# A change to a kernel

A Trainium2 kernel in Tile. Each change is traced through the code before it is run; then its result is given, and at the end why.

## The inputs

From the reference program:

~~~python
D_MODEL = 1024
BATCH = 1
SEQ = 1024
DEPTH = 2
GRID_W = 64
CTX_LEN = 256
HEAD_DIM = 64
RWKV_HEADS = 6
GQA_Q_HEADS = 6
GQA_KV_HEADS = 2
GQA_REP = GQA_Q_HEADS // GQA_KV_HEADS
NA_HEADS = 4
RWKV_W = RWKV_HEADS * HEAD_DIM
GQA_W = GQA_Q_HEADS * HEAD_DIM
GQA_KV_W = GQA_KV_HEADS * HEAD_DIM
NA_W = NA_HEADS * HEAD_DIM
D_MIX = RWKV_W + GQA_W + NA_W
DECAY_RANK = 32
ICLR_RANK = 32
RWKV_CONV_W = 3 * RWKV_W + 2 * DECAY_RANK + 2 * ICLR_RANK
RWKV_SPLIT = (RWKV_W, 2 * RWKV_W, 3 * RWKV_W, 3 * RWKV_W + 2 * DECAY_RANK)
_SPLIT_SIZES = (RWKV_CONV_W, RWKV_W, GQA_W, GQA_KV_W, GQA_KV_W, GQA_W, NA_W, NA_W, NA_W, NA_W)
D_IN = sum(_SPLIT_SIZES)
SPLIT_POINTS = tuple(int(s) for s in np.cumsum(_SPLIT_SIZES)[:-1])
Q_BLOCK = 128
NA_WIN_ROWS = 8
NA_WIN_COLS = 16
ROPE_THETA = 10000.0
DEEPNORM_ALPHA = (2 * DEPTH) ** 0.25
DEEPNORM_BETA = (8 * DEPTH) ** -0.25
LN_EPS = 1e-5
RMS_EPS = 1e-6
GN_EPS = 64e-5
kernel_name = 'hymba_style_rwkv7_gqa_natten_dit'
def setup_inputs(seed: int = 0) -> dict:
    key = jax.random.key(seed)
    ks = jax.random.split(key, 24)
    def n(k, shape):
        return jax.random.normal(k, shape, jnp.float32)
    inv_d = D_MODEL ** -0.5
    return {
        'x': n(ks[0], (BATCH, SEQ, D_MODEL)),
        'c': n(ks[1], (BATCH, D_MODEL)),
        'ctx': n(ks[2], (BATCH, CTX_LEN, D_MODEL)),
        'c_ctx': n(ks[3], (D_MODEL,)),
        'w_mod': n(ks[4], (DEPTH, D_MODEL, 3 * D_MODEL)) * (0.5 * inv_d),
        'b_mod': 0.01 * n(ks[5], (DEPTH, 3 * D_MODEL)),
        'w_in': n(ks[6], (DEPTH, D_MODEL, D_IN)) * inv_d,
        'w_out': n(ks[7], (DEPTH, D_MIX, D_MODEL)) * (DEEPNORM_BETA * D_MIX ** -0.5),
        'rwkv_conv': jnp.array([0.25, 0.5, 0.25], jnp.float32)[None, :, None]
                     + 0.05 * n(ks[8], (DEPTH, 3, RWKV_CONV_W)),
        'decay_w0': n(ks[9], (DEPTH, 2, RWKV_W)),
        'decay_w2': 0.1 * n(ks[10], (DEPTH, 2, DECAY_RANK, RWKV_W)),
        'iclr_a0': 0.5 * n(ks[11], (DEPTH, 2, RWKV_W)),
        'iclr_a2': 0.1 * n(ks[12], (DEPTH, 2, ICLR_RANK, RWKV_W)),
        'rwkv_k_k': 0.85 + 0.05 * n(ks[13], (DEPTH, RWKV_W)),
        'rwkv_k_a': 1.0 + 0.05 * n(ks[14], (DEPTH, RWKV_W)),
        'rwkv_r_k': 0.1 * n(ks[15], (DEPTH, RWKV_HEADS, HEAD_DIM)),
        'rwkv_gn_g': 1.0 + 0.05 * n(ks[16], (DEPTH, RWKV_W)),
        'rwkv_gn_b': 0.01 * n(ks[17], (DEPTH, RWKV_W)),
        'gqa_q_norm': 1.0 + 0.05 * n(ks[18], (DEPTH, HEAD_DIM)),
        'gqa_k_norm': 1.0 + 0.05 * n(ks[19], (DEPTH, HEAD_DIM)),
        'na_rpb': 0.1 * n(ks[20], (DEPTH, NA_HEADS, 2 * NA_WIN_ROWS - 1, 2 * NA_WIN_COLS - 1)),
        'ln_g': 1.0 + 0.05 * n(ks[21], (DEPTH, D_MODEL)),
        'ln_b': 0.01 * n(ks[22], (DEPTH, D_MODEL)),
    }
def setup_inputs(seed=0):
    import zlib
    import numpy as np
    out = dict(_drawn_inputs(seed))
    spreads = {}
    factors = {'ctx': 8.0,
     'c_ctx': 5.728,
     'b_mod': 8.0,
     'decay_w2': 8.0,
     'iclr_a0': 3.971,
     'iclr_a2': 4.967,
     'rwkv_k_k': 29.394,
     'rwkv_k_a': 8.0,
     'rwkv_r_k': 2.894,
     'rwkv_gn_g': 8.0,
     'rwkv_gn_b': 64.0,
     'gqa_q_norm': 8.0,
     'gqa_k_norm': 8.0,
     'na_rpb': 64.0,
     'ln_b': 3.888}
    for name, (base, spread) in spreads.items():
        noise = np.random.default_rng([zlib.crc32(name.encode()), seed]).standard_normal(out[name].shape)
        drawn = base * np.exp(spread * noise) if base else spread * noise
        out[name] = __import__('jax').numpy.asarray(drawn.astype(out[name].dtype))
    for name, factor in factors.items():
        out[name] = (out[name] * factor).astype(out[name].dtype)
    return out
~~~

## The kernel

This version passes the check below. Parts that the changes do not touch are left out, as marked.

~~~python
from contextlib import ExitStack
import numpy as np
import concourse.bass as bass
import concourse.tile as tile
from concourse import mybir
F32 = mybir.dt.float32
F32R = mybir.dt.float32r
AF = mybir.ActivationFunctionType
ALU = mybir.AluOpType
AX = mybir.AxisListType
PSUM = bass.MemoryType.PSUM
DRAM = bass.MemoryType.DRAM
D = 1024
T = 1280
TC = 256
TL = 1024
DEPTH = 2
# ... lines 18 to 27 left out
M_R, M_K, M_V, M_DA, M_RG = (0, 1, 2), (3, 4, 5), (6, 7, 8), 9, (10, 11, 12)
M_AQ, M_AK, M_AV, M_AG = (13, 14, 15), 16, 17, (18, 19, 20)
M_NQ, M_NK, M_NV, M_NG = (21, 22), (23, 24), (25, 26), (27, 28)
PC_W, PC_KK, PC_KA, PC_RK, PC_GG, PC_GB, PC_A0, PC_QN, PC_KN, PC_LG, PC_LB, NPC = (
    0, 30, 33, 36, 39, 42, 45, 51, 52, 53, 61, 69)
def body(tc, a):
    nc = tc.nc
    st = ExitStack()
    const = st.enter_context(tc.tile_pool(name="const", bufs=1))
# ... lines 37 to 44 left out
    pp = const.tile([128, DEPTH, NPC], F32, tag="pp", name="pp")
# ... lines 46 to 84 left out
    def mod_steps(groups, pool, psum, rowp, **kw):
        new = lambda: psum.tile([128, 512], F32, tag="pm", name="pm")
# ... lines 87 to 89 left out
        for i, (l, g, k) in enumerate(todo):
            if k == 0:
                pm = new()
# ... lines 93 to 101 left out
    gate_d = dt_("gate_d", [8, 128, T])
# ... lines 103 to 114 left out
    with tc.tile_pool(name="zt", bufs=1) as ztp:
# ... lines 116 to 119 left out
    def open_h(l):
        s1 = ExitStack()
        hp = s1.enter_context(tc.tile_pool(name=f"h{l}", bufs=1, side="right", reuse_waits="tile"))
# ... lines 123 to 132 left out
        eng.tensor_tensor(out=hlo[:, :, sl], in0=tmp, in1=hhi[:, :, sl], op=ALU.subtract)
    def layer_proj(l, hd, lay, mid):
        last = l == DEPTH - 1
        s1, hhi, hlo = hd
        sw = ExitStack()
        wps = [sw.enter_context(tc.tile_pool(name=f"w{l}", bufs=2, reuse_waits="tile"))]
        s2 = ExitStack()
        sp = s2.enter_context(tc.tile_pool(name=f"s{l}", bufs=2, reuse_waits="tile"))
        lay.update(lowrank(l, const, s2.enter_context(tc.tile_pool(name=f"aw{l}", bufs=1, reuse_waits="tile"))))
        aw = lay["aw"]
        op_ = s1.enter_context(tc.tile_pool(name=f"o{l}", bufs=2, side="right", reuse_waits="tile"))
# ... lines 144 to 164 left out
        def proj(m, evac, blocks=(0, 1, 2)):
# ... lines 166 to 168 left out
        def conv_raw():
# ... lines 170 to 172 left out
            def ev(b, ps):
                t0, n = GAP[b]
                nc.scalar.copy(raw[:, 1 + t0:1 + t0 + n], ps)
            return raw, ev
        def conv(m, raw, tag, blocks=(0, 1, 2)):
            o = sp.tile([128, 1281], F32, tag=tag, name=tag)
            c0, c1 = (0, 1281) if 0 in blocks else (257, 1281)
            w = [pp[:, l, PC_W + 10 * i + m:PC_W + 10 * i + m + 1] for i in range(3)]
            nc.vector.tensor_scalar(out=o[:, c0:c1], in0=raw[:, c0 + 1:c1 + 1], scalar1=w[1], scalar2=None, op0=ALU.mult)
            nc.vector.scalar_tensor_tensor(out=o[:, c0:c1], in0=raw[:, c0:c1], scalar=w[0], in1=o[:, c0:c1], op0=ALU.mult, op1=ALU.add)
            nc.vector.scalar_tensor_tensor(out=o[:, c0:c1], in0=raw[:, c0 + 2:c1 + 2], scalar=w[2], in1=o[:, c0:c1], op0=ALU.mult, op1=ALU.add)
            return o
        def conv_proj(m, tag, blocks=(0, 1, 2)):
            raw, ev = conv_raw()
            proj(m, ev, blocks)
            return conv(m, raw, tag, blocks)
        def spill(dst, src, blocks=(0, 1, 2)):
            if 0 in blocks:
                nc.sync.dma_start(out=dst[:, 0:TC], in_=src[:, 0:TC])
            nc.sync.dma_start(out=dst[:, TC:T], in_=src[:, 257:1281])
        blks = (1, 2) if last else (0, 1, 2)
# ... lines 194 to 202 left out
        for i in range(4):
# ... lines 204 to 206 left out
            if i < 2:
                d = sp.tile([98, T], F32R, tag="v", name="zstk")
                nc.vector.memset(stg[96:98, :], 1.0)
                nc.scalar.copy(d, stg[0:98, :])
            else:
                d = sp.tile([96, T], F32R, tag=f"astk{i}", name="astk", bufs=1)
                astk.append(d)
                nc.scalar.copy(d, stg[0:96, :])
            nc.vector.tensor_tensor(out=d[64:96, :], in0=stg[64:96, :], in1=d[64:96, :], op=ALU.subtract)
            if i < 2:
                nc.gpsimd.dma_start(out=zs_d[i], in_=d)
        for c in range(3):
            k = conv_proj(M_K[c], "k") if c else conv(M_K[0], first[1][2][0], "k")
            kkh = sp.tile([128, 1281], F32, tag="kkh", name="kkh", bufs=1)
            nc.scalar.activation(out=kkh, in_=k, func=AF.Square, scale=pp[:, l, PC_KK + c:PC_KK + c + 1])
            r = conv_proj(M_R[c], "r", blks)
            spill(rw_d[0, c], r, blks)
# ... lines 224 to 232 left out
            nc.vector.scalar_tensor_tensor(out=rv, in0=k, scalar=pp[:, l, PC_KK + c:PC_KK + c + 1], in1=rv, op0=ALU.mult, op1=ALU.mult)
# ... lines 234 to 236 left out
            for b in allb:
# ... lines 238 to 244 left out
                for d in range(2):
                    ps = pq.tile([128, 512], F32, tag="pq", name="psa")
                    nc.tensor.matmul(out=ps[:, :n], lhsT=aw[d][0:96, 128 * c:128 * c + 128], rhs=astk[d][:, u0:u0 + n], start=True, stop=True)
                    th = sp.tile([128, 512], F32, tag=f"th{d}", name="th")
                    nc.scalar.activation(out=th[:, :n], in_=ps[:, :n], func=AF.Tanh, scale=0.5, bias=dp[:, l, 6 + 3 * d + c:7 + 3 * d + c])
                    kd = sp.tile([128, 512], F32, tag=f"kd{d}", name="kd")
                    nc.gpsimd.tensor_tensor(out=kd[:, :n], in0=th[:, :n], in1=p2[:, :n], op=ALU.mult)
                    nc.gpsimd.tensor_tensor(out=kd[:, :n], in0=kd[:, :n], in1=p1[:, :n], op=ALU.add)
                    nc.vector.scalar_tensor_tensor(out=th[:, :n], in0=th[:, :n], scalar=1.0, in1=kkh[:, t0:t0 + n], op0=ALU.add, op1=ALU.mult)
                    nc.sync.dma_start(out=rw_d[2 + d, c, :, u0:u0 + n], in_=kd[:, :n])
                    nc.sync.dma_start(out=rw_d[4 + d, c, :, u0:u0 + n], in_=th[:, :n])
                    kds.append(kd)
                if b in blks:
                    nc.gpsimd.tensor_tensor(out=p1[:, :n], in0=kds[0][:, :n], in1=kds[1][:, :n], op=ALU.add)
                    nc.vector.scalar_tensor_tensor(out=p1[:, :n], in0=r[:, t0:t0 + n], scalar=pp[:, l, PC_RK + c:PC_RK + c + 1], in1=p1[:, :n], op0=ALU.mult, op1=ALU.mult)
                    bonus.append((b, p1))
            v = conv_proj(M_V[c], "v")
            for g in range(3):
                tts = range(4 * g, min(4 * g + 4, 10))
                pt = pq.tile([128, 4, 128], F32, tag="pq", name="pt")
                for j, tt in enumerate(tts):
                    c0 = 128 * tt + (1 if tt >= 2 else 0)
# ... lines 267 to 269 left out
                nc.scalar.copy(vt[:, :n, :], pt[:, :n, :])
# ... lines 271 to 280 left out
        s2.close()
        s3 = ExitStack()
        sp = s3.enter_context(tc.tile_pool(name=f"t{l}", bufs=2, reuse_waits="tile"))
        rope = []
        def qk_proj(m, gcol, e, sc, dst, blocks):
            raw = sp.tile([128, T], F32, tag="qr", name="qr")
            sq = sp.tile([128, T], F32, tag="sq", name="sq")
            lo = 0 if 0 in blocks else TC
# ... lines 289 to 292 left out
            proj(m, ev, blocks)
            for b in blocks:
# ... lines 295 to 310 left out
            nc.vector.tensor_tensor(out=raw[:, TC:], in0=raw[:, TC:], in1=rot, op=ALU.add)
            nc.sync.dma_start(out=dst[:, lo:], in_=raw[:, lo:])
        def n_proj(m, scale, dst, blocks):
# ... lines 314 to 318 left out
            proj(m, ev, blocks)
        def g_proj(m, dst, blocks):
            def ev(b, ps):
                t0, n = BLK[b]
                o = op_.tile([128, 512], F32, tag="o", name="o")
                nc.scalar.activation(out=o[:, :n], in_=ps, func=AF.Tanh, scale=0.5)
                nc.vector.scalar_tensor_tensor(out=o[:, :n], in0=o[:, :n], scalar=1.0, in1=ps, op0=ALU.add, op1=ALU.mult)
                nc.sync.dma_start(out=dst[:, t0:t0 + n], in_=o[:, :n])
            proj(m, ev, blocks)
        def pair(dst, i):
            return dst[2 * i:2 * i + 2].rearrange("h d t -> (h d) t")
        qk_proj(M_AK, pp[:, l, PC_KN:PC_KN + 1], 1, 1.0 / 64, pair(k_d, 0), allb)
        qk_proj(M_AQ[0], pp[:, l, PC_QN:PC_QN + 1], 0, 1.0, pair(q_d, 0), blks)
        wvh = sp.tile([128, KT, 384], F32R, tag="wvh", name="wvh", bufs=1)
        wvl = sp.tile([128, KT, 384], F32R, tag="wvl", name="wvl", bufs=1)
        for g in range(4):
            wf = wps[-1].tile([128, 2, 384], F32, tag="wf", name="wf", bufs=1)
            nc.sync.dma_start(out=wf, in_=a["wv"][l, :, 2 * g:2 * g + 2])
            nc.scalar.copy(wvh[:, 2 * g:2 * g + 2], wf)
            nc.gpsimd.tensor_tensor(out=wvl[:, 2 * g:2 * g + 2], in0=wf, in1=wvh[:, 2 * g:2 * g + 2], op=ALU.subtract)
        for i in (1, 2):
            qk_proj(M_AQ[i], pp[:, l, PC_QN:PC_QN + 1], 0, 1.0, pair(q_d, i), blks)
        for tt in range(10):
            tsl = slice(128 * tt, 128 * tt + 128)
            ps = pj.tile([128, 384], F32, tag="pj", name="pv")
            for k in range(KT):
                nc.tensor.matmul(out=ps, lhsT=hhi[:, k, tsl], rhs=wvh[:, k], start=(k == 0), stop=False)
                nc.tensor.matmul(out=ps, lhsT=hhi[:, k, tsl], rhs=wvl[:, k], start=False, stop=False)
                nc.tensor.matmul(out=ps, lhsT=hlo[:, k, tsl], rhs=wvh[:, k], start=False, stop=(k == KT - 1))
            o = op_.tile([128, 384], F32, tag="o", name="ov")
            nc.scalar.copy(o, ps)
            nc.sync.dma_start(out=v_d[tt], in_=o)
        s3.close()
        sw.close()
        sq_.close()
        mid()
        wps.append(s1.enter_context(tc.tile_pool(name=f"v{l}", bufs=2, side="right", reuse_waits="tile")))
        for i, m in enumerate(M_NK):
            n_proj(m, 1.0, pair(k_d, 1 + i), allb)
        for i, m in enumerate(M_NQ):
            n_proj(m, 0.125, pair(q_d, 3 + i), blks)
        for i, m in enumerate(M_RG + M_AG + M_NG):
            g_proj(m, gate_d[i], blks)
        s1.close()
    def h_first(hd):
        with ExitStack() as es:
            wp = es.enter_context(tc.tile_pool(name="wm", bufs=16, reuse_waits="tile"))
            xp = es.enter_context(tc.tile_pool(name="xs", bufs=4, reuse_waits="tile"))
            pm = es.enter_context(tc.tile_pool(name="pm", bufs=2, space=PSUM))
            wts = list(mod_steps(((0, 1), (0, 0)), wp, pm, lambda: xp.tile([128, 512], F32, tag="ro", name="ro", bufs=2)))
            for b in range(5):
                x = xp.tile([128, KT, 256], F32, tag="x", name="x")
# ... lines 371 to 376 left out
    def lowrank(l, pool, apool):
        zw = [pool.tile([98, 384], F32R, tag=f"zw{d}", name=f"zw{d}") for d in range(2)]
        aw = [apool.tile([96, 384], F32R, tag=f"aw{d}", name=f"aw{d}") for d in range(2)]
        with tc.tile_pool(name=f"lr{l}", bufs=2) as lp:
            for dst, src, w0 in ((zw, "w2", 1), (aw, "a2", 0)):
                for d in range(2):
# ... lines 383 to 386 left out
                    nc.vector.tensor_tensor(out=dst[d][32:64, :], in0=s[32:64, :], in1=dst[d][32:64, :], op=ALU.subtract)
                    if w0:
                        for j in range(2):
                            nc.sync.dma_start(out=s[96 + j:97 + j, :], in_=a["w0"][l, d:d + 1])
                        nc.vector.tensor_copy(dst[d][96:98, :], s[96:98, :])
                        nc.vector.tensor_tensor(out=dst[d][96:98, :], in0=s[96:98, :], in1=dst[d][96:98, :], op=ALU.subtract)
# ... lines 393 to 396 left out
    NW = T // 128
# ... lines 398 to 401 left out
    def rwkv(l, lay):
        last = l == DEPTH - 1
        es = ExitStack()
        rp = es.enter_context(tc.tile_pool(name=f"rw{l}", bufs=1, reuse_waits="tile"))
        r2 = es.enter_context(tc.tile_pool(name=f"rx{l}", bufs=1, reuse_waits="tile"))
        pb = es.enter_context(tc.tile_pool(name=f"pb{l}", bufs=1, space=PSUM))
# ... lines 408 to 418 stand in the diff
        msk = rp.tile([128, 2, 64], F32, tag="msk", name="msk")
        nc.sync.dma_start(out=msk, in_=a["msk"])
        omk = rp.tile([128, 32], F32, tag="omk", name="omk")
        nc.sync.dma_start(out=omk, in_=a["omk"])
        mkl = rp.tile([128, 32], F32, tag="mkl", name="mkl")
        for d in range(2):
            for q in QSA[d]:
                nc.vector.tensor_copy(mkl[q:q + 32], msk[q:q + 32, d, 0:32])
        NG = 4
        G = [rp.tile([128, 4, 3, 2, 128], F32, tag=f"G{i}", name=f"G{i}") for i in range(NG)]
        for g in G:
            for p in range(2):
                o = slice(64 * p, 64 * p + 64)
                nc.vector.tensor_copy(g[o, :, :, p, 64:128],
                                      ident[o, 64 * p:64 * p + 64].unsqueeze(1).unsqueeze(1).to_broadcast([64, 4, 3, 64]))
                if last:
# ... lines 435 to 440 left out
        prep = {}
        pend = []
        def wave_pre(w):
            dc = r2.tile([128, 2, 4, 3], F32, tag="dc", name="dc", bufs=4)
            prep[w] = dict(dc=dc, d=[])
            for d in range(2):
                t0 = 128 * wave_block(w, d)
                need_r = not (last and t0 < TC)
                ld = {}
                for nm, ix in (("r", 0), ("kk", 1), ("kd", 2 + d), ("bd", 4 + d)):
                    if nm == "r" and not need_r:
                        continue
                    t = r2.tile([128, 3, 128], F32, tag="ld" + nm, name="ld" + nm, bufs=2 if nm in ("r", "kk") else 1)
                    nc.sync.dma_start(out=t, in_=rw_d[ix, :, :, t0:t0 + 128].rearrange("c p t -> p c t"))
                    ld[nm] = t
                ps = pa.tile([128, 384], F32, tag="pp", name="psz")
                zs = r2.tile([98, 128], F32R, tag="zs", name="zs", bufs=2)
                nc.gpsimd.dma_start(out=zs, in_=zs_d[d, :, t0:t0 + 128])
# ... lines 459 to 465 stand in the diff
                lp = r2.tile([128, 3, 4, 33], F32, tag="lp", name="lp", bufs=2)
                iv = r2.tile([128, 3, 4, 32], F32, tag="iv", name="iv")
                o = 1 - d
                nc.gpsimd.memset(lp[:, :, :, 32 * d:32 * d + 1], 1.0)
                nc.scalar.activation(out=lp[:, :, :, o:o + 32], in_=cu, func=AF.Exp, scale=-0.5 * EM05)
                nc.scalar.activation(out=iv, in_=cu, func=AF.Exp, scale=0.5 * EM05)
                nc.vector.tensor_copy(dc[:, d], lp[:, :, :, 32 * o:32 * o + 1].rearrange("p c j o -> p (j o) c"))
                kb = r2.tile([128, 3, 4, 64], F32, tag="kb", name="kb", bufs=2)
                v4 = lambda t: t.rearrange("p c (j t) -> p c j t", t=32)
                nc.vector.tensor_tensor(out=kb[:, :, :, 32 * d:32 * d + 32], in0=v4(ld["kd"]), in1=iv, op=ALU.mult)
                nc.gpsimd.tensor_tensor(out=kb[:, :, :, 32 - 32 * d:64 - 32 * d], in0=v4(ld["bd"]), in1=iv, op=ALU.mult)
                nc.vector.tensor_tensor(out=v4(ld["kk"]), in0=v4(ld["kk"]), in1=lp[:, :, :, d:d + 32], op=ALU.mult)
                if need_r:
                    nc.gpsimd.tensor_tensor(out=v4(ld["r"]), in0=v4(ld["r"]), in1=lp[:, :, :, o:o + 32], op=ALU.mult)
                prep[w]["d"].append((kb, ld["kk"], ld.get("r")))
        def wave_low(w):
            ps = pa.tile([128, 4, 3, 32], F32, tag="pp", name="psl")
            for d in range(2):
                kb, kk, _ = prep[w]["d"][d]
                for j in range(4):
                    for c in range(3):
                        for p in range(2):
                            q = QSA[d][p]
                            rs_ = slice(64 * p, 64 * p + 64)
                            nc.tensor.matmul(out=ps[q:q + 32, j, c, :], lhsT=kb[rs_, c, j, 32 - 32 * d:64 - 32 * d], rhs=kk[rs_, c, 32 * j:32 * j + 32],
                                             start=True, stop=True, tile_position=(64 * p, q))
            low = r2.tile([128, 4, 3, 32], F32, tag="low", name="low")
            nc.vector.tensor_tensor(out=low, in0=ps, in1=mkl.unsqueeze(1).unsqueeze(1).to_broadcast([128, 4, 3, 32]), op=ALU.mult)
            nc.sync.dma_start(out=ls_d[w % 2], in_=low)
            prep[w]["low"] = low
            for d in range(2):
                for p in range(2):
                    q = QSA[d][p]
                    for b in range(2):
                        ln = 64 * d + 24 * (1 - p) + 12 * b
                        nc.sync.dma_start(out=lin[ln:ln + 12], in_=ls_d[w % 2, q + 16 * b:q + 16 * b + 16, :, :, 16 * b:16 * b + 16].rearrange("i j c t -> (j c) i t"))
        def wave_fill(w):
            prep[w]["g"] = []
            for d in range(2):
                kb, kk, r = prep[w]["d"][d]
                g = G[(2 * w + d) % NG]
                for p in range(2):
                    rs_ = slice(64 * p, 64 * p + 64)
                    gv = g[rs_, :, :, p, :].rearrange("q j c f -> q c j f")
                    nc.vector.tensor_copy(gv[:, :, :, 0:32], kk[rs_].rearrange("p c (j t) -> p c j t", t=32))
                    if r is not None:
                        nc.scalar.copy(gv[:, :, :, 32:64], r[rs_].rearrange("p c (j t) -> p c j t", t=32))
                prep[w]["g"].append(g)
        def wave_gram(w):
            for d in range(2):
                g, kb = prep[w]["g"][d], prep[w]["d"][d][0]
                for j in range(4):
                    gt = pa.tile([128, 3, 128], F32, tag="pp", name="gt")
                    for c in range(3):
                        for p in range(2):
                            rs_ = slice(64 * p, 64 * p + 64)
# ... lines 522 to 535 stand in the diff
            e = r2.tile([128, 16, 16], F32, tag="e", name="e")
            nc.gpsimd.memset(e, 0.0)
            nc.gpsimd.memset(e.rearrange("p i t -> p (i t)")[:, 0:256:17], 1.0)
            tmp_ = r2.tile([128, 64], F32, tag="tmp", name="tmp")
            for j in range(15):
                n = 15 - j
                tmp = tmp_[:, 0:n * (j + 1)].rearrange("p (n k) -> p n k", k=j + 1)
                nc.vector.tensor_tensor(out=tmp, in0=nn[:, j + 1:, j:j + 1].to_broadcast([128, n, j + 1]),
                                        in1=e[:, j:j + 1, :j + 1].to_broadcast([128, n, j + 1]), op=ALU.mult)
                nc.vector.tensor_tensor(out=e[:, j + 1:, :j + 1], in0=e[:, j + 1:, :j + 1], in1=tmp, op=ALU.subtract)
            et = r2.tile([128, 16, 16], F32, tag="et", name="et")
# ... lines 547 to 551 left out
                        ln = 64 * d + 24 * (1 - p) + 12 * b
                        for ix, src in ((d, e), (1 - d, et)):
                            nc.sync.dma_start(
                                out=inv_d[w % 2, ix, q + 16 * b:q + 16 * b + 16, :, 16 * b:16 * b + 16].rearrange("i c t -> c i t"),
                                in_=src[ln:ln + 12])
            di = []
            for ix in range(2):
# ... lines 559 to 580 stand in the diff
            gs, dc, tt = pr["g"], pr["dc"], pr["tt"]
            yst = None
            if not (last and w < 2):
                yst = r2.tile([128, 4, 3, 64], F32, tag="yst", name="yst")
            for j in range(4):
                s = 4 * w + j
                x, xn = X[s % NX], X[(s + 1) % NX]
# ... lines 588 to 601 left out
                for f in pend:
                    f()
                pend.clear()
                rsb = r2.tile([128, 3, 64], F32, tag="rsb", name="rsb")
                nc.scalar.copy(rsb, rs)
                for c in range(3):
                    for d in range(2):
                        for p in range(2):
                            q = QSA[d][p]
                            nc.tensor.matmul(out=sa[q:q + 32, c, :], lhsT=tt[q:q + 32, jc[d], c, :], rhs=rsb[q:q + 32, c, :],
                                             start=True, stop=True, tile_position=(q, q))
                for d in range(2):
                    for p in range(2):
                        q = QSA[d][p]
                        eng = nc.scalar.copy if d == 0 else nc.vector.tensor_copy
                        eng(x[q:q + 32, d, :, p, :], sa[q:q + 32])
# ... lines 618 to 622 left out
                if s < 4 * NW - 1:
                    for p in range(2):
                        o = slice(64 * p, 64 * p + 64)
                        nc.vector.tensor_tensor(out=xn[o, :, :, p, :], in0=z[o], in1=dcj(dc[o, 0, j], j), op=ALU.mult)
                if yst is not None:
                    pend.append(lambda j=j, x=x, jc=jc: out_step(w, j, x, jc, gs, yst))
            for f in pend:
                f()
            pend.clear()
        def out_step(w, j, x, jc, gs, yst):
# ... lines 633 to 638 left out
            nc.scalar.copy(yst[:, j], y)
            if j == 3:
                for d in range(2):
                    for p in range(2):
                        q = QSA[d][p]
                        nc.sync.dma_start(out=y_d[d, 128 * w:128 * w + 128, :][:, 192 * p:192 * p + 192].rearrange("(j t) f -> t j f", t=32),
# ... lines 645 to 677 stand in the diff
            for j in range(4):
                st_ = (7 if b < 2 else 47) - 4 * b - j
                nc.sync.dma_start(out=hv(yb)[32 * j:32 * j + 32], in_=y_d[1, 32 * st_:32 * st_ + 32, :])
# ... lines 681 to 687 stand in the diff
            nc.scalar.activation(out=yb, in_=y, func=AF.Square)
            nc.vector.tensor_reduce(out=sm[:, 1], in_=yb, op=ALU.add, axis=AX.X)
            nc.vector.tensor_scalar(out=sm[:, 1], in0=sm[:, 1], scalar1=1.0 / 64, scalar2=GN_EPS, op0=ALU.mult, op1=ALU.add)
# ... lines 691 to 697 stand in the diff
                nc.scalar.activation(out=y.rearrange("p (c e) v -> p c (e v)", e=2)[:, c], in_=ps[:, c], func=AF.Identity,
                                     scale=pp[:, l, PC_GG + c:PC_GG + c + 1], bias=pp[:, l, PC_GB + c:PC_GB + c + 1])
            ybc = y.rearrange("p (c e) v -> p c (e v)", e=2)
# ... lines 701 to 706 stand in the diff
        es = ExitStack()
        kw = dict(side="right", reuse_waits="tile")
        ap1 = es.enter_context(tc.tile_pool(name=f"at{l}", bufs=1, **kw))
        ap2 = es.enter_context(tc.tile_pool(name=f"au{l}", bufs=2, **kw))
        pst = es.enter_context(tc.tile_pool(name=f"pst{l}", bufs=3, space=PSUM, side="right"))
        py = es.enter_context(tc.tile_pool(name=f"py{l}", bufs=1, space=PSUM, side="right"))
# ... lines 713 to 719 left out
        def load_k(h):
# ... lines 721 to 723 left out
            nc.scalar.copy(k1, sg_)
            nc.gpsimd.tensor_tensor(out=k2[0:64, :], in0=sg_[0:64, :], in1=k1[0:64, :], op=ALU.subtract)
            nc.vector.tensor_scalar(out=k2[64:65, :], in0=sg_[64:65, :], scalar1=0.0, scalar2=1.0, op0=ALU.mult, op1=ALU.add)
            return k1, k2
        def load_q(h):
# ... lines 729 to 731 left out
            nc.scalar.copy(q1[:, lo:], sg_[:, lo:])
            nc.scalar.copy(q2[0:64, lo:], q1[0:64, lo:])
            nc.gpsimd.tensor_tensor(out=q1[64:128, lo:], in0=sg_[64:128, lo:], in1=q1[64:128, lo:], op=ALU.subtract)
# ... lines 735 to 739 left out
        def pair_max(q, k, jobs, nq, bias):
            nm = ap2.tile([128, 8], F32, tag="nm", name="nm")
            for i, (q0, kts, mps) in enumerate(jobs):
                for qt in range(nq // 128):
# ... lines 744 to 746 left out
                    for n_, (c0, o, bcol) in enumerate(pcs):
                        sp_ = pst.tile([128, 512], F32, tag="st", name="sm")
                        nc.tensor.matmul(out=sp_[:, :o], lhsT=q[0][:, qc:qc + 128], rhs=k[0][:, c0:c0 + o], start=True, stop=True)
                        if bcol is None:
                            nc.vector.tensor_reduce(out=mx[:, n_:n_ + 1], in_=sp_[:, :o], op=ALU.max, axis=AX.X)
                        else:
                            jk = ap2.tile([128, 512], F32, tag="jk", name="jk", bufs=1)
                            nc.vector.tensor_tensor_reduce(out=jk[:, :o], in0=sp_[:, :o], in1=bias[0][:, bcol:bcol + o], scale=1.0, scalar=-3.0e38,
                                                           op0=ALU.add, op1=ALU.max, accum_out=mx[:, n_:n_ + 1])
# ... lines 756 to 758 left out
            for i, (q0, kts, mps) in enumerate(jobs):
# ... lines 760 to 762 left out
                nc.scalar.copy(q[1][64:65, q0:q0 + nq], mt[64:65, :nq])
                yield
        def pair_main(q, k, v, jobs, nq, och, bias):
            rl = ap2.tile([128, 512], F32, tag="rl", name="rl", bufs=1)
            gt = ap2.tile([128, 512], F32, tag="gt", name="gtl")
            ct, cr = divmod(och, 128)
            for i, (q0, _, _) in enumerate(jobs):
                nc.sync.dma_start(out=gt[64 * i:64 * i + 64, :nq], in_=gate_d[ct, cr:cr + 64, q0:q0 + nq])
# ... lines 771 to 776 left out
            def weigh():
                for i, kts, pt, f in todo:
                    for x_, (kc, bc) in enumerate(kts):
# ... lines 780 to 782 left out
            for g in range(0, nk, per):
                new = []
                for i, (q0, ktiles, _) in enumerate(jobs):
# ... lines 786 to 790 left out
                    for x_, (kc, bc) in enumerate(kts):
# ... lines 792 to 796 left out
                    if b0 is None:
                        nc.scalar.activation(out=pt[:, :w], in_=sp_[:, :w], func=AF.Exp)
                    else:
                        in1 = bias[1][:, b0:b0 + 4 * 64 + 2 * 64 * (len(kts) - 1)]
                        in1 = bass.AP(tensor=in1.tensor, offset=in1.offset, ap=[in1.ap[0], [128, len(kts)], [1, 256]])
                        nc.vector.tensor_tensor(out=pt[:, :w].rearrange("p (a b) -> p a b", b=256), in0=sp_[:, :w].rearrange("p (a b) -> p a b", b=256), in1=in1, op=ALU.add)
                        nc.scalar.activation(out=pt[:, :w], in_=pt[:, :w], func=AF.Exp)
                    eng = nc.vector if i else nc.gpsimd
                    if g == 0:
                        sums[i] = pt
                    else:
                        eng.tensor_tensor(out=acc[i][:, :w], in0=sums[i][:, :w], in1=pt[:, :w], op=ALU.add)
# ... lines 809 to 815 left out
            for i, (q0, ktiles, _) in enumerate(jobs):
# ... lines 817 to 821 left out
            nc.scalar.copy(ys[:, :nq], y[:, :nq])
            nc.scalar.copy(rl[:, :nq], ls[:, :nq])
            def inv(c):
                nc.vector.reciprocal(rl[:, c:c + 128], rl[:, c:c + 128])
            def fin():
                nc.gpsimd.tensor_tensor(out=ys[:, :nq], in0=ys[:, :nq], in1=gt[:, :nq], op=ALU.mult)
                nc.gpsimd.tensor_tensor(out=gt[:, :nq], in0=ys[:, :nq], in1=rl[:, :nq], op=ALU.mult)
                for i, (q0, _, _) in enumerate(jobs):
                    nc.sync.dma_start(out=yg_d[ct, cr:cr + 64, q0:q0 + nq], in_=gt[64 * i:64 * i + 64, :nq])
# ... lines 831 to 848 left out
        def heads():
            for h in range(6):
# ... lines 851 to 854 left out
                if not last:
                    yield q, k, v, ctx_jobs, 128, och, None
                yield q, k, v, [(TC + 512 * b, all_k, all_m) for b in range(2)], 512, och, None
            for h in range(4):
# ... lines 859 to 864 left out
                if not last:
# ... lines 866 to 871 left out
        while True:
            nxt = next(hs, None)
            mg = None
            npc = 0
            if nxt is not None:
                q, k, v, jobs, nq, och, bias = nxt
                mg = pair_max(q, k, jobs, nq, bias)
                npc = sum(len(j[2](t)) for j in jobs for t in range(nq // 128)) + 2
            if cur is not None:
# ... lines 881 to 884 left out
                for i, _ in enumerate(pair_main(*cur)):
# ... lines 886 to 888 left out
                    while mg is not None and done < npc * (i + 1) // nit:
                        next(mg, None)
                        done += 1
            if mg is not None:
                for _ in mg:
                    pass
            cur = nxt
            if cur is None:
                break
        for f in tail:
            f()
        es.close()
    def out_weights(l, es, est):
        w1 = es.enter_context(tc.tile_pool(name=f"ow{l}", bufs=1, reuse_waits="tile"))
        w0 = est.enter_context(tc.tile_pool(name=f"of{l}", bufs=1, reuse_waits="tile"))
        wh, wl = [], []
        for m in range(8):
            wf = w0.tile([128, KT, 128], F32, tag="wf", name="wf")
            nc.sync.dma_start(out=wf, in_=a["wout"][l, m].rearrange("p (k c) -> p k c", k=KT))
            wh.append(w1.tile([128, KT, 128], F32R, tag=f"wh{m}", name="wh"))
            wl.append(w1.tile([128, KT, 128], F32R, tag=f"wl{m}", name="wl"))
            nc.scalar.copy(wh[m], wf)
            nc.gpsimd.tensor_tensor(out=wl[m], in0=wf, in1=wh[m], op=ALU.subtract)
        return w1, wh, wl
    def out_proj(l, es, ow, x_src, x_dst, hd):
        last = l == DEPTH - 1
# ... lines 915 to 917 left out
        def fetch(b, ys, ks):
            t0 = 256 * b
            for k in ks:
                yf = w3.tile([128, n], F32, tag="yf", name="yf", bufs=2)
                nc.sync.dma_start(out=yf, in_=yg_d[k, :, t0:t0 + n])
                yh = w3.tile([128, n], F32R, tag="yh", name="yh", bufs=NY)
                yl = w3.tile([128, n], F32R, tag="yl", name="yl", bufs=NY)
                nc.scalar.copy(yh, yf)
                nc.gpsimd.tensor_tensor(out=yl, in0=yf, in1=yh, op=ALU.subtract)
                ys.append((yh, yl))
        w3 = es.enter_context(tc.tile_pool(name=f"oy{l}", bufs=2, reuse_waits="tile"))
        order = [1, 4, 2, 3] + ([] if last else [0])
        ys = []
        fetch(order[0], ys, range(KT))
        w2 = es.enter_context(tc.tile_pool(name=f"ox{l}", bufs=2, reuse_waits="tile"))
        pl = es.enter_context(tc.tile_pool(name=f"ol{l}", bufs=1, space=PSUM))
        pj = es.enter_context(tc.tile_pool(name=f"oj{l}", bufs=7, space=PSUM))
# ... lines 935 to 948 left out
        def add(b, i, ps, s):
            j = 1 if b == 0 else 0
            for m in range(4 * i, 4 * i + 4):
                nc.vector.scalar_tensor_tensor(out=s[:, m], in0=ps[m % 4][:, :n], scalar=gm[:, m, j:j + 1], in1=s[:, m], op0=ALU.mult, op1=ALU.add)
        if not last:
            gb = w1.tile([128, 2, KT, 2], F32, tag="gb", name="gb")
            lg, lb = (pp[:, l, c:c + KT].unsqueeze(2).to_broadcast([128, KT, 2]) for c in (PC_LG, PC_LB))
# ... lines 956 to 958 left out
            nc.vector.tensor_tensor(out=gb[:, 1], in0=gb[:, 1], in1=sh, op=ALU.add)
        def norm(b, s):
            t0 = 256 * b
            sq = w2.tile([128, KT, n], F32, tag="sq", name="sq", bufs=1)
            mb = w2.tile([128, n], F32, tag="mb", name="mb")
            tot = w2.tile([128, n], F32, tag="tot", name="tot", bufs=1)
            def total(v):
                nc.vector.tensor_reduce(out=tot, in_=v.rearrange("p k t -> p t k"), op=ALU.add, axis=AX.X)
            total(s)
            yield
            pm = pl.tile([128, 2, n], F32, tag="pl", name="pm")
            nc.tensor.matmul(out=pm[:, 0], lhsT=ones, rhs=tot, start=True, stop=True)
            nc.scalar.activation(out=mb, in_=pm[:, 0], func=AF.Copy, scale=-1.0 / D)
            nc.vector.tensor_tensor(out=s, in0=s, in1=mb.unsqueeze(1).to_broadcast([128, KT, n]), op=ALU.add)
# ... lines 973 to 975 left out
            nc.tensor.matmul(out=pm[:, 1], lhsT=ones, rhs=tot, start=True, stop=True)
            nc.scalar.activation(out=mb, in_=pm[:, 1], func=AF.Sqrt, scale=1.0 / D, bias=eps[:, 3:4])
            nc.vector.reciprocal(mb, mb)
            for h_ in range(2):
                ks = slice(4 * h_, 4 * h_ + 4)
                nc.vector.tensor_tensor(out=s[:, ks], in0=s[:, ks], in1=mb.unsqueeze(1).to_broadcast([128, 4, n]), op=ALU.mult)
            if not last:
                j = 1 if b == 0 else 0
                make_h([(gb[:, 0, k, j:j + 1], gb[:, 1, k, j:j + 1]) for k in range(KT)], hd, b, s, sq, nc.vector)
            for m in range(8):
                nc.scalar.activation(out=s[:, m], in_=s[:, m], func=AF.Identity, scale=pp[:, l, PC_LG + m:PC_LG + m + 1], bias=pp[:, l, PC_LB + m:PC_LB + m + 1])
            o0 = t0 - TC if last else t0
# ... lines 988 to 990 left out
        for x_, b in enumerate(order):
# ... lines 992 to 995 left out
            for k, ps in enumerate(half(0, ys)):
                if k == 3:
                    next(nm, None)
            add(b, 0, ps, s)
            if nxt is not None:
                fetch(nxt, yn, range(0, NY - KT))
            for k, ps in enumerate(half(1, ys)):
                if k == 4:
                    next(nm, None)
                elif k == 3 and nxt is not None:
                    fetch(nxt, yn, range(NY - KT, NY - KT + 2))
                elif k == 5 and nxt is not None:
                    fetch(nxt, yn, range(NY - KT + 2, NY - KT + 4))
                elif k == 7 and nxt is not None:
                    fetch(nxt, yn, range(NY - KT + 4, KT))
            add(b, 1, ps, s)
# ... lines 1012 to 1016 left out
        es.close()
    hd = open_h(0)
    h_first(hd)
    for l in range(DEPTH):
        lay = {}
        layer_proj(l, hd, lay, lambda: rwkv(l, lay))
        attention(l)
        so = ExitStack()
        with ExitStack() as es:
            ow = out_weights(l, so, es)
            if l == 0:
                wp = es.enter_context(tc.tile_pool(name="wn", bufs=3, reuse_waits="tile"))
# ... lines 1029 to 1035 stand in the diff
def arrays(inp):
    f = np.ascontiguousarray
    x, ctx = np.asarray(inp["x"])[0], np.asarray(inp["ctx"])[0]
    o = {}
    xa = np.concatenate([ctx, x], 0).T
    o["xT"] = f(xa.reshape(KT, 128, T).transpose(1, 0, 2))
# ... lines 1042 to 1050 left out
    o["w0"], o["w2"], o["a2"] = (f(inp[n]) for n in ("decay_w0", "decay_w2", "iclr_a2"))
# ... lines 1052 to 1065 left out
    o["pp"] = f(np.concatenate(
# ... lines 1067 to 1077 left out
    o["msk"] = f(np.stack([np.tile(fw, (4, 1)), np.tile(bw, (4, 1))], 1).astype(np.float32))
    of, ob = (ii >= 16) & (t < 16), (ii < 16) & (t >= 16)
    o["omk"] = f(np.concatenate([ob, of, ob, of], 0).astype(np.float32))
# ... lines 1081 to 1113 left out
~~~

## The check

Each version is built for the chip and then run in the instruction-level simulator with its race detector on. The run must end, and the outputs must be finite and agree with the reference within bounds. A version can fail by a data race, a semaphore race, a deadlock, NaN or inf, wrong values, a read of memory that it has not written, or a refusal by the build. The simulator fills memory that was never written with NaN and refuses most reads of bytes that still belong to an earlier tile. Tile gives a tile its slot at its first write; tiles of one tag take their slots in the order in which the code first writes them, while other ready work may be reordered; a deadlock over slots is found when the kernel is built.

## Change 1, to the kernel above

~~~diff
--- before.py
+++ after.py
@@ -408,11 +408,9 @@
         pa = es.enter_context(tc.tile_pool(name=f"pa{l}", bufs=2, space=PSUM))
         chs = pb.tile([128, 512], F32, tag="ch", name="ch")
         rs = sa = chs[:, 0:192].rearrange("p (c v) -> p c v", c=3)
-        ma = chs[:, 192:480].rearrange("p (j c t) -> p j c t", j=3, c=3)
         zt_ = pb.tile([128, 512], F32, tag="z", name="z")
         z = zt_[:, 0:384].rearrange("p (d c v) -> p d c v", d=2, c=3)
         y = zt_[:, 0:192].rearrange("p (c v) -> p c v", c=3)
-        mb = zt_[:, 384:480].rearrange("p (j c t) -> p j c t", j=1, c=3)
         zw = lay["zw"]
         tri = rp.tile([128, 2, 128], F32, tag="tri", name="tri")
         nc.sync.dma_start(out=tri, in_=a["tri"])
@@ -459,7 +457,7 @@
                 nc.tensor.matmul(out=ps, lhsT=zs, rhs=zw[d], start=True, stop=True)
                 th = r2.tile([128, 384], F32, tag="th", name="th")
                 nc.scalar.activation(out=th, in_=ps, func=AF.Tanh, scale=0.5)
-                nc.vector.tensor_scalar(out=th, in0=th, scalar1=1.0, scalar2=None, op0=ALU.add)
+                nc.gpsimd.tensor_scalar(out=th, in0=th, scalar1=1.0, scalar2=None, op0=ALU.add)
                 cu = pa.tile([128, 3, 4, 32], F32, tag="pp", name="pcu")
                 for c in range(3):
                     nc.tensor.matmul(out=cu[:, c], lhsT=th[:, 128 * c:128 * c + 128], rhs=tri[:, d], start=True, stop=True)
@@ -522,14 +520,14 @@
                             os_ = slice(64 - 64 * p, 128 - 64 * p)
                             nc.tensor.matmul(out=gt[os_, c, :], lhsT=kb[rs_, c, j, :], rhs=g[rs_, j, c, p, :],
                                              start=True, stop=True, tile_position=(64 * p, 64 - 64 * p))
-                    for p in range(2):
+                    for p, eng in ((0, nc.scalar.copy), (1, nc.scalar.copy)):
                         os_ = slice(64 - 64 * p, 128 - 64 * p)
-                        gd = g[os_, j, :, p, :]
-                        nc.vector.tensor_tensor(out=gd[:, :, 0:64], in0=gt[os_, :, 0:64],
-                                                in1=msk[os_, d].unsqueeze(1).to_broadcast([64, 3, 64]), op=ALU.mult)
-                        nc.scalar.copy(gd[:, :, 64:128], gt[os_, :, 64:128])
+                        eng(g[os_, j, :, p, :], gt[os_])
+                for p in range(2):
+                    os_ = slice(64 - 64 * p, 128 - 64 * p)
+                    gd = g[os_, :, :, p, 0:64]
+                    nc.gpsimd.tensor_tensor(out=gd, in0=gd, in1=msk[os_, d].unsqueeze(1).unsqueeze(1).to_broadcast([64, 4, 3, 64]), op=ALU.mult)
         def wave_inv(w):
-            low = prep[w]["low"]
             nn = r2.tile([128, 16, 16], F32, tag="nn", name="nn")
             nc.vector.tensor_copy(nn[0:64], lin[0:64].rearrange("p i t -> p t i"))
             nc.vector.tensor_copy(nn[64:128], lin[64:128])
@@ -559,22 +557,24 @@
                 t = r2.tile([128, 4, 3, 32], F32, tag=f"di{ix}", name=f"di{ix}")
                 nc.sync.dma_start(out=t.rearrange("p j c t -> p (j c) t"), in_=inv_d[w % 2, ix])
                 di.append(t)
+            prep[w]["di"] = di
+        def wave_merge(w):
+            low, di = prep[w]["low"], prep[w]["di"]
             po = r2.tile([128, 4, 3, 32], F32, tag="po", name="po", bufs=1)
             tt = r2.tile([128, 4, 3, 32], F32, tag="tt", name="tt", bufs=2)
             for lhs, rhs in ((None, di[0]), (po, di[1])):
+                mg = pa.tile([128, 4, 3, 32], F32, tag="pp", name="mg")
                 for j in range(4):
-                    pm = ma[:, j] if j < 3 else mb[:, 0]
                     for c in range(3):
                         for d in range(2):
                             for p in range(2):
                                 q = QSA[d][p]
-                                nc.tensor.matmul(out=pm[q:q + 32, c, :], lhsT=(low if lhs is None else lhs)[q:q + 32, j, c, :],
+                                nc.tensor.matmul(out=mg[q:q + 32, j, c, :], lhsT=(low if lhs is None else lhs)[q:q + 32, j, c, :],
                                                  rhs=rhs[q:q + 32, j, c, :], start=True, stop=True, tile_position=(q, q))
-                for m_, js, nj in ((ma, slice(0, 3), 3), (mb, slice(3, 4), 1)):
-                    if lhs is None:
-                        nc.vector.tensor_tensor(out=po[:, js], in0=m_, in1=omk.unsqueeze(1).unsqueeze(1).to_broadcast([128, nj, 3, 32]), op=ALU.mult)
-                    else:
-                        nc.vector.tensor_tensor(out=tt[:, js], in0=m_, in1=di[1][:, js], op=ALU.subtract)
+                if lhs is None:
+                    nc.vector.tensor_tensor(out=po, in0=mg, in1=omk.unsqueeze(1).unsqueeze(1).to_broadcast([128, 4, 3, 32]), op=ALU.mult)
+                else:
+                    nc.vector.tensor_tensor(out=tt, in0=mg, in1=di[1], op=ALU.subtract)
             prep[w]["tt"] = tt
         def wave_chain(w):
             pr = prep.pop(w)
@@ -645,33 +645,10 @@
                                           in_=yst[q:q + 32].rearrange("t j c v -> t j (c v)"))
         def dcj(v, j):
             return bass.AP(tensor=v.tensor, offset=v.offset, ap=[v.ap[0], [21 - 6 * j, 2], [1, 3], [0, 64]])
-        wave_pre(0)
-        wave_low(0)
-        wave_inv(0)
-        wave_fill(0)
-        wave_gram(0)
-        wave_pre(1)
-        wave_low(1)
-        for w in range(NW):
-            wave_chain(w)
-            if w + 1 < NW:
-                wave_inv(w + 1)
-                wave_fill(w + 1)
-                wave_gram(w + 1)
-            if w + 2 < NW:
-                wave_pre(w + 2)
-                wave_low(w + 2)
-        for f in pend:
-            f()
-        es.close()
-    def rwkv_out(l, es, blocks):
-        o2 = es.enter_context(tc.tile_pool(name=f"ro{l}", bufs=3, reuse_waits="tile"))
-        po = es.enter_context(tc.tile_pool(name=f"po{l}", bufs=2, space=PSUM))
-        for b in blocks:
-            y = o2.tile([128, 6, 64], F32, tag="yf", name="yf")
-            yb = o2.tile([128, 6, 64], F32, tag="yb", name="yb")
-            bv = o2.tile([128, 3, 128], F32, tag="bv", name="bv", bufs=2)
-            gt = o2.tile([128, 3, 128], F32, tag="go", name="go", bufs=2)
+        def out_block(b, odd):
+            t4 = ("ldkk", "ldr") + (("th", "iv") if odd else ("ldkd", "ldbd"))
+            y, yb = (r2.tile([128, 6, 64], F32, tag=t, name="yo", bufs=2) for t in t4[:2])
+            bv, gt = (r2.tile([128, 3, 128], F32, tag=t, name="go", bufs=1) for t in t4[2:])
             hv = lambda t: t.rearrange("p h v -> p (h v)")
             ts_ = slice(128 * b, 128 * b + 128)
             nc.sync.dma_start(out=hv(y), in_=y_d[0, ts_, :])
@@ -681,7 +658,7 @@
             nc.sync.dma_start(out=bv, in_=rw_d[6, :, :, ts_].rearrange("c p t -> p c t"))
             nc.sync.dma_start(out=gt, in_=gate_d[0:3, :, ts_].rearrange("c p t -> p c t"))
             nc.gpsimd.tensor_tensor(out=y, in0=y, in1=yb, op=ALU.add)
-            sm = o2.tile([128, 2, 6], F32, tag="sm", name="sm")
+            sm = r2.tile([128, 2, 6], F32, tag="sm", name="sm")
             nc.vector.tensor_reduce(out=sm[:, 0], in_=y, op=ALU.add, axis=AX.X)
             nc.vector.tensor_scalar(out=sm[:, 0], in0=sm[:, 0], scalar1=-1.0 / 64, scalar2=None, op0=ALU.mult)
             nc.vector.tensor_tensor(out=y, in0=y, in1=sm[:, 0].unsqueeze(2).to_broadcast([128, 6, 64]), op=ALU.add)
@@ -691,7 +668,7 @@
             nc.gpsimd.tensor_tensor(out=sm[:, 1], in0=sm[:, 1], in1=nhalf[:, 0:1].to_broadcast([128, 6]), op=ALU.pow)
             nc.vector.tensor_tensor(out=yb.rearrange("p (c e) v -> p e c v", e=2), in0=y.rearrange("p (e c) v -> p e c v", e=2),
                                     in1=sm[:, 1].rearrange("p (e c) -> p e c", e=2).unsqueeze(3).to_broadcast([128, 2, 3, 64]), op=ALU.mult)
-            ps = po.tile([128, 3, 128], F32, tag="ps", name="ps")
+            ps = pa.tile([128, 3, 128], F32, tag="pp", name="pso")
             for c in range(3):
                 nc.tensor.transpose(ps[:, c], hv(yb)[:, 128 * c:128 * c + 128], ident)
             for c in range(3):
@@ -701,6 +678,30 @@
             nc.gpsimd.tensor_tensor(out=ybc, in0=ybc, in1=bv, op=ALU.add)
             nc.vector.tensor_tensor(out=ybc, in0=ybc, in1=gt, op=ALU.mult)
             nc.sync.dma_start(out=yg_d[0:3, :, ts_].rearrange("c p t -> p c t"), in_=ybc)
+        wave_pre(0)
+        wave_low(0)
+        wave_inv(0)
+        wave_fill(0)
+        wave_gram(0)
+        wave_merge(0)
+        wave_pre(1)
+        wave_low(1)
+        for w in range(NW):
+            wave_chain(w)
+            if w + 1 < NW:
+                wave_inv(w + 1)
+                wave_fill(w + 1)
+                wave_gram(w + 1)
+            if w + 1 < NW:
+                wave_merge(w + 1)
+            if w + 2 < NW:
+                wave_pre(w + 2)
+                wave_low(w + 2)
+            for i, b in enumerate((w, 11 - w) if w > 5 else (0, 1) if w == 1 and not last else ()):
+                out_block(b, i)
+        for f in pend:
+            f()
+        es.close()
     def attention(l):
         last = l == DEPTH - 1
         lo = TC if last else 0
@@ -1029,7 +1030,6 @@
                 pm = es.enter_context(tc.tile_pool(name="pn", bufs=2, space=PSUM))
                 for _ in mod_steps(((0, 2), (1, 1), (1, 0), (1, 2)), wp, pm, lambda: wp.tile([128, 512], F32, tag="ro", name="ro", bufs=1)):
                     pass
-            rwkv_out(l, es, ([] if l else [0, 1]) + [5, 6, 4, 7, 3, 8, 2, 9])
         hd = None if l == DEPTH - 1 else open_h(l + 1)
         out_proj(l, so, ow, a["xT"] if l == 0 else x2_d, x2_d if l == 0 else a["out"], hd)
     st.close()
~~~

### Trace

**1. Hunks in order.**
- a. In `rwkv` setup, the views `ma` (bank of `chs`) and `mb` (bank of `zt_`) go.
- b. In `wave_pre`, the `+1` on `th` moves to GpSimd.
- c. In `wave_gram`, the masked VectorE evacuation of `gt` becomes two full ScalarE copies into `G`. A GpSimd multiply of `g[os_, :, :, p, 0:64]` by `msk` follows per `d`.
- d. `wave_inv` is cut in two. `prep[w]["di"]` is stored and the new `wave_merge` uses one `mg` tile of tag `pp` per trip of its loop.
- e. `rwkv_out` and its pools `ro`, `po` go. `out_block(b, odd)` replaces it inside `rwkv`, with `r2` tags `ldkk`, `ldr`, `th`, `iv`, `ldkd`, `ldbd`, `sm` and PSUM tag `pp`.
- f. The driver loop moves below `out_block`, with `wave_merge` and `out_block` calls added.
- g. The call `rwkv_out(l, es, ...)` after `out_weights` goes.

**2. Hunk b: is the operand legal on GpSimd?** `th` is an SBUF tile `[128, 384]` F32, written by ScalarE from PSUM `ps`. The GpSimd instruction touches only `th`, so the Trainium skill's rule that GpSimd cannot reach PSUM is kept. The matmuls into `cu` read `th` afterwards, as a tile dependency.

**3. Hunk c: do shapes and masked bytes agree?** `gt` is `[128, 3, 128]`; `gt[os_]` is `[64, 3, 128]`, and `g[os_, j, :, p, :]` is `[64, 3, 128]`. The old pair covered columns 0:64 masked and 64:128 raw; the copy covers 0:128 raw. After the `j` loop, `gd` is `[64, 4, 3, 64]` and the mask is `[64, 64]` broadcast to the same shape. Each element is masked once, in SBUF. For `p = 0`, `os_` is 64:128, while the gram matmul reads `g[rs_, j, c, p, :]` with `rs_` 0:64, so the in-place multiply does not hit the matmul's operand. The values are equal to the old ones.

**4. Hunk d: size and names.** `mg` is 4·3·32 = 384 fp32 = 1536 bytes, inside one 2 KiB bank. The first trip writes `mg` from `low` and `di[0]`, then `po = mg * omk`; the second takes a new `mg` from `po` and `di[1]`, then `tt = mg - di[1]`. Each VectorE instruction has one PSUM input. `prep[w]["low"]` comes from `wave_low(w)` and `prep[w]["di"]` from `wave_inv(w)`; both precede `wave_merge(w)` in the driver, and `tt` precedes `wave_chain(w)`, which pops the entry. No unwritten name appears here.

**5. Hunk e: do the borrowed tags make a slot cycle?** At `w = 6` the order is `wave_pre(8)`, `wave_low(8)`, `out_block(6, 0)`, `out_block(5, 1)`. Tag `ldkk` has two slots, and both hold the `kk` of wave 8 until `wave_fill(8)`, which is written in trip 7. So `y` of `out_block(6)` cannot be first written until `wave_fill(8)` has run. Tag `pp` then orders `pso` before the `gt` of `wave_gram(8)`. Does `wave_fill(8)` need `pso` or a later `pp` tile? It reads `kk` and `r` and writes `G[0]` and `G[1]`, last read by wave 6. It comes after `wave_chain(7)`, whose `tt` and `G` were made in trip 6 before `out_block`. No `pp` tile lies between, so `wave_fill(8)` can run ahead and release the slots. Tags `th`, `iv`, `ldkd`, `ldbd` hold transients of `wave_pre`, released within it. No cycle follows from these lines.

**6. Are the `y_d` blocks ready?** At `w = 1` in layer 0, block 0 reads backward steps 7..4 (wave 1) and block 1 steps 3..0 (wave 0). At `w = 6`, block 6 reads steps 47 − 24 − j = 23..20 (wave 5) and block 5 reads 27..24 (wave 6). At `w = 9`, block 9 reads 11..8 (wave 2) and block 2 reads 39..36 (wave 9). The forward rows are written by waves up to `w`. `wave_chain` ends with `for f in pend: f()`, so the `y_d` stores of wave `w` are written in the code before `out_block`. This is sound.

**7. Who writes the other DRAM operands of `out_block`?** It reads `rw_d[6, :, :, ts_]` and `gate_d[0:3, :, ts_]`. For `rw_d[6]`, the store lies in lines left out, presumably with `bonus` before `s2.close()`; those lines are not judged. For `gate_d`, the printed writer is:

`for i, m in enumerate(M_RG + M_AG + M_NG): g_proj(m, gate_d[i], blks)`

M_RG has three entries, so `gate_d[0]`, `[1]` and `[2]` are written for `i = 0, 1, 2`. Where does that stand against `rwkv`? In `layer_proj` the order is `s3.close()`, `sw.close()`, `sq_.close()`, `mid()`, then the `n_proj` loops, then this `g_proj` loop. `mid` is `lambda: rwkv(l, lay)`. The whole of `rwkv`, `out_block` included, is therefore traced before any `gate_d` store of that layer.

**8. Follow it in layer 0.** At `w = 1`, `out_block(0, 0)` issues `nc.sync.dma_start(out=gt, in_=gate_d[0:3, :, ts_]...)` with `ts_` 0:128. `gate_d` is made by `gate_d = dt_("gate_d", [8, 128, T])` near the top, and no printed line has stored into it by then. Could Tile move the later `g_proj` store in front? Its tracking follows program order: the load comes first, so the store becomes a write-after-read that waits for it. The load thus meets bytes that no instruction has written. If run, NaN would go through `nc.vector.tensor_tensor(out=ybc, in0=ybc, in1=gt, op=ALU.mult)` to `yg_d[0:3]` and on to `out_proj`.

**9. Was this order sound before?** The old `rwkv_out` was called after `attention(l)` and `out_weights`, hence after `layer_proj` with its `g_proj` loop had ended. Moving it into `rwkv` without moving M_RG's projections loses that order. In layer 1 the same load would fetch layer 0's gates, wrong but finite, which comes later than layer 0's fault.

**10. Remaining places.** The removed `ma` and `mb` have no printed user left. `pso` `[128, 3, 128]` is 1536 bytes, one bank. `sm` and the new `yo` and `go` tiles match their tags' shapes in size (384 floats), so only `sm` adds space.

**11. Weighing.** The slot order, shapes, engines and `y_d` order close. The `gate_d[0:3]` load in layer 0 precedes its only printed writer in program order, on every schedule. The forecast is a read of never-written memory at the first `out_block`. The same defect could be reported as NaN downstream, but the unwritten read is what is met first.

Verdict before the run: it reads memory that it has not written, or goes out of bounds (chance of passing: 3 in 100).

### Result

The version produced NaN or inf.

~~~text
NonfiniteError: gate_d_92 has 49152 nan elements, 100%
~~~

## Trying a fix

Steps 7 and 8 found it: the 49152 NaN elements of `gate_d_92`, 100%, are 3·128·128, one `gate_d[0:3, :, ts_]` load. The three `M_RG` projections must precede `mid()`, before `s3.close()`, while their weight pool is open; later gates keep rows 3 to 7.

~~~diff
--- before.py
+++ after.py
@@ -349,4 +349,6 @@
             nc.scalar.copy(o, ps)
             nc.sync.dma_start(out=v_d[tt], in_=o)
+        for i, m in enumerate(M_RG):
+            g_proj(m, gate_d[i], blks)
         s3.close()
         sw.close()
@@ -358,6 +360,6 @@
         for i, m in enumerate(M_NQ):
             n_proj(m, 0.125, pair(q_d, 3 + i), blks)
-        for i, m in enumerate(M_RG + M_AG + M_NG):
-            g_proj(m, gate_d[i], blks)
+        for i, m in enumerate(M_AG + M_NG):
+            g_proj(m, gate_d[3 + i], blks)
         s1.close()
     def h_first(hd):
~~~

Rows 0 to 2 are now stored before `out_block` loads them, in both layers; layer 1 skips the context blocks on both sides. `g_proj` reuses `op_` tag `o` and the open pools, so no printed tile is added. The left-out body of `proj` likely takes any `m` in any order. A slot cycle or wrong value behind the NaN remains possible, but step 5's order holds on recount. Chance of passing: 85 in 100.

The patched version passed the check.

The run confirms that the load in `out_block` now meets written gates and that the version passes, though it was not run on a chip. The patch cures the fault and keeps the whole change. The place before `s3.close()` was a choice and not a need: the three projections have to stand before `mid()`, and `s3.close()` does not close the weight pool `wps[0]`, which stays open until `sw.close()`. That `proj` takes any `m` in any order was a guess at left-out lines; the pass bears it out for this order only.

## Why change 1 failed

The rule is the code's own program order: a load traced before a store reads what stood there earlier, and the later store becomes only a write-after-read.

A chip would be harmed too (not run): layer 0 would multiply by whatever DRAM held, and layer 1 by layer 0's gates. The code settles this.

The trace in hindsight. The forecast named the real cause, but not the reported class: the verdict was a read of memory that it has not written, and the run reported NaN or inf, which step 11 allowed for only downstream. Steps 7 and 8 decided it. One slip stands in step 10: `sm` is `[128, 2, 6]`, 12 floats per partition under a tag of its own, not 384; nothing rests on it. The message names `gate_d` itself, so the NaN was caught at the load.

Step 5 leans on unprinted lines of `wave_chain` and `wave_inv`, and step 7 on a guess about `rw_d[6]`. The patched version keeps the same `out_block` code and passes, so its slots close at the build, and its `y_d` and `rw_d[6]` loads meet written rows in the simulator.

To carry over. When a consumer is moved into an earlier phase, list everything that it reads and find the write of each in program order, in every layer: a write left over from an earlier layer gives finite but wrong values.
